# Gated delta, linear attention and state space layers with sample decoding

A Trainium2 kernel in Tile, and a series of changes to it. Each change is traced through the code, then its result is given.

The kernel runs one layer of gated delta and gated linear attention heads, then one state space layer, over 512 prompt tokens and 8 sample columns. `project_half` multiplies weights and activations, each split into a high and a low part, on the tensor engine into PSUM banks; the vector, scalar and GpSimd engines do the elementwise work. Prompt tokens go in four chunks of 128, and the state is carried from chunk to chunk in rotating tiles such as `sn`. `ssd_group` runs four times, each time over eight heads in four pairs, with decay rows read back from the DRAM scratch `ldr`. Tile orders the engines by the accesses to each tile, and the slot counts in `BUFS` and `PBUFS` decide how many tiles of a tag can be live at once.

## The inputs

The reference program's inputs, by name, type and shape:

~~~text
x_prompt: float32 [1, 512, 1024]
x_sample: float32 [8, 1, 1024]
state_gdn_conv: float32 [1, 8, 3, 3072]
state_gdn: float32 [1, 8, 8, 128, 128]
state_gla: float32 [1, 8, 4, 128, 256]
state_ssd_conv: float32 [1, 8, 3, 3072]
state_ssd: float32 [1, 8, 32, 64, 128]
e_pre_g: float32 [1, 1024]
e_post_g: float32 [1, 1024]
e_w_in: float32 [1, 1024, 7200]
e_conv_w: float32 [1, 4, 3072]
e_conv_b: float32 [1, 3072]
gdn_a_log: float32 [1, 8]
gdn_dt_bias: float32 [1, 8]
gdn_norm_g: float32 [1, 128]
gla_w_lr: float32 [1, 16, 512]
gla_b_lr: float32 [1, 512]
gla_norm_g: float32 [1, 256]
e_w_out: float32 [1, 2048, 1024]
o_pre_g: float32 [1, 1024]
o_post_g: float32 [1, 1024]
o_w_in: float32 [1, 1024, 5152]
ssd_conv_w: float32 [1, 4, 3072]
ssd_conv_b: float32 [1, 3072]
ssd_dt_bias: float32 [1, 32]
ssd_a_log: float32 [1, 32]
ssd_d: float32 [1, 32]
ssd_norm_g: float32 [1, 2048]
o_w_out: float32 [1, 2048, 1024]
~~~

## The kernel

This version passes the check below. Parts that the changes do not touch are left out, as marked.

~~~python
from contextlib import ExitStack
import concourse.bass as bass
import concourse.tile as tile
from concourse import mybir
from concourse._compat import with_exitstack
from concourse.masks import make_identity
F32 = mybir.dt.float32
F32R = mybir.dt.float32r
BF16 = mybir.dt.bfloat16
U8 = mybir.dt.uint8
AF = mybir.ActivationFunctionType
ALU = mybir.AluOpType
MULT, ADD, SUB, MIN, MAX, POW = ALU.mult, ALU.add, ALU.subtract, ALU.min, ALU.max, ALU.pow
P = 128
D = 1024
NK = D // P
TP = 512
NS = 8
T = TP + NS
HALF = (slice(0, 256), slice(256, T))
GROUPS = ((0, 1), (2, 3, 4))
C = 128
NC = TP // C
EPS = 1e-6
GH = 8
LH = 4
SH = 32
SG = 4
E_K, E_V, E_GG, E_B, E_A = 1024, 2048, 3072, 4096, 4104
E_LQ, E_LK, E_LV, E_LG, E_LR = 4112, 4624, 5136, 6160, 7184
O_X, O_B, O_C, O_DT = 2048, 4096, 4608, 5120
DKS = float(128 ** -0.5)
POOL_SPLIT = ((0, 8), (5, 8), (3, 8), (0, 8))
NXR = 2
PSET = ()
HEADN = 2
HEADT = ("dec", 2)
BG = 10
WARM = 17
AT = (2, 4, 6, 6, 7)
WEN = "dp"
STAGE = ("st", 4)
FINE = 0
SLOW = (3, 4)
SQD = ((0, 0), (1, 0), (2, 0), (3, 0))
SHARE = ((0, 0),(1,0), (2, 0), (3, 0), (4, 0)), ((0, 0), (2, 0))
LAST = (5, {7: ("dec", 2), 6: ("st",), 5: ("mix",)}), (4, {7: ("dec", 2), 6: ("st",)})
ALIAS = {}
@with_exitstack
def kernel_body(
# ... lines 51 to 60 left out
    e_post_g: bass.AP,
    e_w_in: bass.AP,
    e_conv_w: bass.AP,
    e_conv_b: bass.AP,
# ... lines 65 to 85 left out
    gla_p: bass.AP,
    ssd_conv_p: bass.AP,
    ssd_p: bass.AP,
    gdn_conv_s: bass.AP,
    gdn_s: bass.AP,
    gla_s: bass.AP,
    ssd_conv_s: bass.AP,
    ssd_s: bass.AP,
):
    nc = tc.nc
    act, dve, pool, pe = nc.scalar, nc.vector, nc.gpsimd, nc.tensor
    dma = nc.sync.dma_start
    cst = ctx.enter_context(tc.tile_pool(name="cst", bufs=1))
    wrk = ctx.enter_context(tc.tile_pool(name="wrk", bufs=1))
    drm = ctx.enter_context(tc.tile_pool(name="drm", bufs=1, space=bass.MemoryType.DRAM))
    psm = ctx.enter_context(tc.tile_pool(name="psm", bufs=1, space=bass.MemoryType.PSUM))
    BUFS = {
        "raw": 2, "w": 5, "ua": 16, "ub": 16, "kq": 8, "ap": 8, "vg": 8, "f1": 4, "pre": 3, "inv": 4, "ch": 5, "of": 4, "dec": 5, "hp": 1, "tail": 1, "kqg": 2, "sg": 2,
        "st": 2, "sb": 2, "smc": 6, "smp": 4, "sms": 9, "jk": 1, "c5": 4, "c2": 1, "jd": 1, "nss": 1, "nrs": 1, "ors": 3, "smt": 1, "s1": 3, "u1": 2, "s2": 3, "smh": 6, "sp": 2, "row": 2,
    }
    npo = [0]
    phase = [0]
    PBUFS = {"pj": 2, "po": 1, "pf": 1, "pr": 2, "px": 1, "ps": 1}
    uid = [0]
    def sb(shape, dt=F32, tag="f1"):
        uid[0] += 1
        return wrk.tile(shape, dt, name=f"{tag}_{uid[0]}", tag=tag, bufs=BUFS[tag])
    def const(shape, name, dt=F32):
        return cst.tile(shape, dt, name=name)
    def bank(tag):
        uid[0] += 1
        if tag == "po":
            tag = ("po", "pf")[npo[0] % 2 if phase[0] < 2 else 0]
            npo[0] += 1
        return psm.tile([P, 512], F32, name=f"{tag}_{uid[0]}", tag=tag, bufs=PBUFS[tag])
    def scratch(shape, name):
        return drm.tile(shape, F32, name=name)
    def c4(ap):
        return ap.rearrange("p (c t) -> p c t", c=NC)
    def bc3(ap, n):
        return ap.unsqueeze(2).to_broadcast([ap.shape[0], ap.shape[1], n])
    def tt(eng, out, a, b, op):
        eng.tensor_tensor(out, a, b, op=op)
    def stt(out, a, s, b, op0, op1):
        dve.scalar_tensor_tensor(out, a, s, b, op0=op0, op1=op1)
    def chunk(c):
        return slice(c * C, (c + 1) * C)
    def chunk_sums(out, src):
        for c in range(NC):
            dve.tensor_tensor_scan(out[:, chunk(c)], ones[0:src.shape[0], :], src[:, chunk(c)], 0.0, op0=MULT, op1=ADD)
    def load_rows(main, extra, tags, between=None):
        rows = []
        for i in range(NC + 1):
            if i == 2 and between:
                between()
            src = main[i * P:(i + 1) * P, :] if i < NC else extra
            rows.append([])
            for q in range(2):
                xt = sb([P, TP], tag=tags[2 * i + q])[0:src.shape[0], :]
                dma(xt, src[:, q * TP:(q + 1) * TP])
                rows[i].append(xt)
        return rows
    def load_w(w, row0, col0):
        raw = sb([P, NK, P], tag="raw")
        dma(raw, w[row0:row0 + D, col0:col0 + P].rearrange("(k p) c -> p k c", p=P))
        return raw
    def xblock(rows, i, k):
        return rows[i][k // 4][:, (k % 4) * P:(k % 4 + 1) * P]
    ident = const([P, P], "ident")
    make_identity(nc, ident)
    ones = const([P, P], "ones")
    pool.memset(ones, 1.0)
    warm = bank("px")
    for i in range(WARM):
        pe.matmul(warm[:, 0:P], ones, ones, start=True, stop=True)
    nhalf = const([P, 64], "nhalf")
    pool.memset(nhalf, -0.5)
    phalf = const([P, 8], "phalf")
# ... lines 164 to 168 left out
    def early():
        dma(grow, e_pre_g[0].rearrange("(t f) -> t f", f=P))
        first.append(load_w(e_w_in[0], 0, E_K))
# ... lines 172 to 193 left out
    def load_wk(w, ks, col0):
        raw = sb([P, NK, P], tag="raw")
        for h in range(2):
            src = w[ks[4 * h] * P:(ks[4 * h] + 4) * P, col0:col0 + P]
            dma(raw[:, 4 * h:4 * h + 4], src.rearrange("(k p) c -> p k c", p=P))
        return raw
# ... lines 200 to 204 left out
    PJ = ["pj", "pj"]
# ... lines 206 to 226 left out
    def project_half(wts, rhs, b):
        ps = bank(PJ[npj[0] % len(PJ)])[:, 0:HALF[b].stop - HALF[b].start]
        npj[0] += 1
        for k in range(NK):
            uh, ul = rhs[k]
            wh, wl = wts[k]
            pe.matmul(ps, wh, uh[b], start=(k == 0), stop=False)
            pe.matmul(ps, wh, ul[b], start=False, stop=False)
            i0 = pe.matmul(ps, wl, uh[b], start=False, stop=(k == NK - 1))
        lastmm[:] = [i0.ins]
        return ps
    def project(wts, rhs):
        return [project_half(wts, rhs, b) for b in range(2)]
    def split_tile(tag):
        if tag == "u":
            return sb([P, 256], F32R, tag="ua"), sb([P, T - 256], F32R, tag="ub")
        t = sb([P, T], F32R, tag=tag)
        return t[:, HALF[0]], t[:, HALF[1]]
    def tick():
        for _ in range(BG):
            if bg and next(bg[0], None) is None:
                bg.pop(0)
    def drain():
        while bg:
            if next(bg[0], None) is None:
                bg.pop(0)
    def proj(w, col0, rhs, row0=0):
        tick()
        return project(split_w(load_w(w, row0, col0)), rhs)
    def hsl(ap, b):
        return ap[:, HALF[b]]
    def rsqrt_cols(out, ssum, scale, eps):
        pool.tensor_scalar(out, ssum, scale, eps, op0=MULT, op1=ADD)
        return pool.tensor_tensor(out, out, nhalf[0:out.shape[0], 0:out.shape[1]], op=POW)
# ... lines 261 to 306 left out
    WE = {"pp": (pool, pool), "dp": (dve, pool), "dd": (dve, dve), "pd": (pool, dve)}[WEN]
# ... lines 308 to 331 left out
    def vec(nm, i=0, half=False):
        t = vhalf if half else vcol
        return t[:, voff[nm] + i:voff[nm] + i + 1]
# ... lines 335 to 390 left out
    def conv_samples(tail, cw, hp, j0, n, step, dst):
        js = slice(j0, j0 + step * (n - 1) + 1, step)
        a = sb([P, n, NS], tag="sms")
        tt(pool, a, tail[:, 3:11, js].rearrange("p b j -> p j b"), bc3(cw[:, 72:96][:, js], NS), MULT)
        tt(pool, a, a, hp[:, js, :], ADD)
        th = sb([P, n, NS], tag="sms")
        act.activation(th, a, AF.Tanh)
        tt(pool, th, th, a, MULT)
        tt(pool, dst, th, a, ADD)
    def conv_states(tail, hist, out_p, out_s):
        dma(out_s[0, :, 0:2, :], hist[0, :, 1:3, :])
        for c0, n in ((0, 3), (3, 4), (7, 4)):
            ps = bank("ps")
            pe.transpose(ps[0:n * 24, 0:P], tail[:, c0:c0 + n].rearrange("p c t -> p (c t)"), ident)
            rows = sb([n * 24, P], tag="row")
            act.activation(rows, ps[0:n * 24, 0:P], AF.Copy)
            if c0 == 0:
                dma(out_p[0, 0].rearrange("c (t f) -> (c t) f", f=P), rows)
            else:
                for c in range(n):
                    dma(out_s[0, c0 - 3 + c, 2, :].rearrange("(t f) -> t f", f=P), rows[c * 24:(c + 1) * 24, :])
    def gate(halves, g=None):
        g = g or sb([P, T], tag="vg")
        th = sb([P, T], tag="f1")
        for b in range(2) if halves else ():
            act.activation(hsl(g, b), halves[b], AF.Copy)
        act.activation(th, g, AF.Tanh, scale=0.5)
        stt(g, th, 1.0, g, ADD, MULT)
        return g
# ... lines 420 to 432 left out
    def log_sigmoid(z_, tag):
        e_ = sb([P, T], tag=tag)
        w_ = sb([P, T], tag=tag)
        stt(e_, z_, -1.0, z_, MULT, MIN)
        act.activation(e_, e_, AF.Exp)
        dve.tensor_scalar(w_, e_, 1.0, None, op0=ADD)
        stt(e_, w_, -1.0, e_, ADD, SUB)
        act.activation(w_, w_, AF.Ln)
        tt(pool, w_, w_, e_, SUB)
        stt(z_, z_, 0.0, w_, MIN, SUB)
# ... lines 443 to 543 left out
    def gdn_qk(h):
        kq[h] = sb([P, T], tag="kq"), sb([P, T], tag="kq")
        for m, col in ((0, E_K), (1, 0)):
            conv(proj(e_w_in[0], col + h * P, u0) if h + m else None, (8 if m == 0 else 0) + h, cvw[0], hpe, taile, kq[h][m])
        gdn_matrices(h)
    def gdn_blocks(h0):
        n = 64
        ub = sb([P, 32, 32], tag="st")[0:n]
# ... lines 552 to 604 left out
    def gdn_chain(heads):
        kds, vss, pos, sos, ss = [], [], [], [], [None] * len(heads)
        for h, vT, g in heads:
            ps = bank("pr")
            for c in range(NC):
                pe.transpose(ps[:, chunk(c)], kq[h][0][:, chunk(c)], ident)
            kds.append(sb([P, NC, C], tag="ch"))
            tt(dve, kds[-1], c4(ps), bc3(kdc[:, :, h], C), MULT)
            ps = bank("pr")
            for c in range(NC):
                pe.transpose(ps[:, chunk(c)], vT[:, chunk(c)], ident)
            vss.append(sb([P, NC, C], tag="ch"))
            tt(dve, vss[-1], c4(ps), bc3(sqk[:, :, h], C), MULT)
            pos.append(bank("po"))
            sos.append(sb([P, NC], tag="smc"))
        for c in range(NC):
            cs = chunk(c)
            if c:
                for i, (h, vT, g) in enumerate(heads):
                    pk = bank("pr")
                    pe.matmul(pk[:, 0:C], kq[h][0][:, cs], ss[i], start=True, stop=True)
                    stt(vss[i][:, c, :], pk[:, 0:C], neg[:, c, h:h + 1], vss[i][:, c, :], MULT, ADD)
            us = []
            for i, (h, vT, g) in enumerate(heads):
                pu = bank("pr")
                pe.matmul(pu[:, 0:C], am[h][0][:, c, :], vss[i][:, c, :], start=True, stop=True)
                us.append(sb([P, C], tag="u1"))
                act.activation(us[i], pu[:, 0:C], AF.Copy, scale=ccol[:, c, h:h + 1])
            for i, (h, vT, g) in enumerate(heads):
                pd = bank("pr")
                pe.matmul(pd[:, 0:C], kds[i][:, c, :], us[i], start=True, stop=True)
                sn = sb([P, C], tag="s1")
                if c:
                    stt(sn, ss[i], glast[:, c, h:h + 1], pd[:, 0:C], MULT, ADD)
                    pe.matmul(pos[i][:, cs], kq[h][1][:, cs], ss[i], start=True, stop=False)
                else:
                    dve.tensor_copy(sn, pd[:, 0:C])
                pe.matmul(pos[i][:, cs], am[h][1][:, c, :], us[i], start=(c == 0), stop=True)
                ss[i] = sn
                junk = sb([P, 256], BF16, tag="jk")[:, 0:C]
                act.activation(junk, pos[i][:, cs], AF.Square, accum_out=sos[i][:, c:c + 1])
        for i, (h, vT, g) in enumerate(heads):
            dma(gdn_p[0, 0, h], ss[i])
            r = sb([P, NC], tag="smc")
            stt(r, sos[i], 1.0 / 128.0, oeps[:, :, h], MULT, ADD)
            tt(pool, r, r, nhalf[:, 0:NC], POW)
            on = sb([P, NC, C], tag="ch")
            tt(dve, on, c4(pos[i]), bc3(r, C), MULT)
            pt = bank("pr")
            for c in range(NC):
                pe.transpose(pt[:, chunk(c)], on[:, c, :], ident)
            of = sb([P, T], tag="of")
            stt(of[:, 0:TP], pt, vec("gdng", 0, True), g[:, 0:TP], MULT, MULT)
            if h < 6:
                dma(odr[h], of[:, 0:TP])
            else:
                kept[h] = of
    def gdn_samples(h0):
        hs = slice(h0, h0 + 4)
        n = 4 * NS
        kv, qv = skq[:, hs, :, 0], skq[:, hs, :, 1]
        for j0, dst in ((8, kv), (0, qv), (16, svg[:, 0, hs])):
            conv_samples(taile, cvw[0], hpe, j0 + h0, 4, 1, dst)
        sq = sb([P, 3, 4, NS], tag="sms")
        tt(pool, sq[:, 0], kv, kv, MULT)
        tt(pool, sq[:, 1], qv, qv, MULT)
        tt(pool, sq[:, 2], kv, qv, MULT)
        ps = bank("ps")
        pe.matmul(ps[:, 0:3 * n], ones, sq.rearrange("p a h b -> p (a h b)"), start=True, stop=True)
        rk = sb([P, 3, 4, NS], tag="sms")
        act.activation(rk.rearrange("p a h b -> p (a h b)"), ps[:, 0:3 * n], AF.Copy)
        r_k = rk[:, 0].rearrange("p h b -> p (h b)")
        rsqrt_cols(r_k, r_k, 1.0, EPS)
        dve.tensor_scalar(rk[:, 1], rk[:, 1], EPS * P, EPS * EPS * P, op0=MULT, op1=ADD)
        tt(dve, rk[:, 2], rk[:, 2], rk[:, 0], MULT)
        kn = sb([P, 4, NS], tag="sms")
        tt(dve, kn, kv, rk[:, 0], MULT)
        er = sb([P, 4, NS], tag="sms")
        tt(dve, er, seg[:, hs], rk[:, 0], MULT)
        oo = sb([P, 4, NS], tag="sms")
        kqw = skq[:, hs].rearrange("p h b m -> p (h b m)")
        for h in range(h0, h0 + 4):
            j = h - h0
            w0 = min(16 * j, 32)
            st = sb([P, NS, C], tag="st")
            dma(st, state_gdn[0, :, h].rearrange("b d e -> d b e"))
            ps = bank("ps")
# ... lines 692 to 757 left out
    def gla_head(h, dec):
# ... lines 759 to 776 left out
        for b in range(2):
            act.activation(hsl(q_, b), hv[b], AF.Copy, scale=DKS)
        tt(dve, q_, q_, e1, MULT)
        hv = proj(e_w_in[0], E_LK + h * P, u0)
        for b in range(2):
            act.activation(hsl(k_, b), hv[b], AF.Copy)
        tt(dve, k_, k_, e2, MULT)
        pool.tensor_copy(sg[:, 0], q_[:, TP:T])
        pool.tensor_copy(sg[:, 1], k_[:, TP:T])
        ps = bank("pr")
        for c in range(NC):
            pe.transpose(ps[:, chunk(c)], k_[:, chunk(c)], ident)
        kt = sb([P, NC, C], tag="ch")
        act.activation(kt, c4(ps), AF.Copy)
        ps = bank("pr")
        for c in range(NC):
            pe.matmul(ps[:, chunk(c)], k_[:, chunk(c)], q_[:, chunk(c)], start=True, stop=True)
        pm = sb([P, NC, C], tag="ch")
        pool.memset(pm, 0.0)
        dve.copy_predicated(pm, tri8.unsqueeze(1).to_broadcast([P, NC, P]), c4(ps))
        so = sb([P, NC], tag="smc")
        s_ = None
        pos = []
        for c in range(NC):
            cs = chunk(c)
            if c % 2 == 0:
                pos.append(bank("po"))
            po = pos[-1][:, (c % 2) * 256:(c % 2) * 256 + 256]
            if c:
                sp = sb([P, 256], tag="sp")
                act.activation(sp, s_, AF.Copy, scale=em[:, c:c + 1])
            pd = bank("pr")
            for s in range(2):
                es = slice(s * P, (s + 1) * P)
                pe.matmul(pd[:, es], kt[:, c, :], vtok[s][:, c, :], start=True, stop=True)
            sn = sb([P, 256], tag="s2")
            act.activation(sn, pd[:, 0:256], AF.Copy, scale=el[:, c:c + 1])
            if c:
                stt(sn, s_, al[:, c:c + 1], sn, MULT, ADD)
            for s in range(2):
                es = slice(s * P, (s + 1) * P)
                pe.matmul(po[:, es], pm[:, c, :], vtok[s][:, c, :], start=True, stop=(c == 0))
                if c:
                    pe.matmul(po[:, es], q_[:, cs], sp[:, es], start=False, stop=True)
            s_ = sn
            junk = sb([P, 256], BF16, tag="jk")
            act.activation(junk, po, AF.Square, accum_out=so[:, c:c + 1])
        dma(gla_p[0, 0, h], s_)
        r = sb([P, NC], tag="smc")
        rsqrt_cols(r, so, 1.0 / 256.0, EPS)
        on = [sb([P, NC, C], tag="ch") for _ in range(2)]
        for g in range(2):
            for s in range(2):
                tt(dve, on[s][:, 2 * g:2 * g + 2, :], pos[g].rearrange("p (c s e) -> p c s e", c=2, s=2)[:, :, s, :],
                   bc3(r[:, 2 * g:2 * g + 2], C), MULT)
        for s in range(2):
            g = gate(proj(e_w_in[0], E_LG + h * 256 + s * P, u0))
            pool.tensor_copy(sg[:, 4 + s], g[:, TP:T])
            pt = bank("pr")
            for c in range(NC):
                pe.transpose(pt[:, chunk(c)], on[s][:, c, :], ident)
            of = sb([P, T], tag="of")[:, 0:TP]
            stt(of, pt, vec("glag", s, True), g[:, 0:TP], MULT, MULT)
            dma(odr[8 + 2 * h + s], of)
        ps = bank("ps")
        for s in range(2):
            pe.transpose(ps[0:NS, s * P:(s + 1) * P], sg[:, 2 + s], ident)
        vr = sb([NS, 256], tag="row")
        act.activation(vr, ps[0:NS, 0:256], AF.Copy)
        vd = scratch([NS, 256], f"vd{h}")
        dma(vd, vr)
        qs = sb([P, 2, NS], tag="sms")
        tt(pool, qs[:, 0], sg[:, 0], las, MULT)
        tt(pool, qs[:, 1], sg[:, 0], sg[:, 1], MULT)
        ps = bank("ps")
        pe.matmul(ps[:, 0:NS], ones, qs[:, 1], start=True, stop=True)
        qk = sb([P, NS], tag="sms")
        act.activation(qk, ps[:, 0:NS], AF.Copy)
        pq = bank("ps")
        for hb in range(2):
            b0 = hb * 4
            st = sb([P, 4, 256], tag="st")
            dma(st, state_gla[0, b0:b0 + 4, h].rearrange("b d e -> d b e"))
            for b in range(4):
                pe.matmul(pq[b * 32:b * 32 + 32, hb * 256:hb * 256 + 256],
                          qs[:, 0, b0 + b:b0 + b + 1].to_broadcast([P, 32]), st[:, b, :], start=True, stop=True)
            vb = sb([P, 4, 256], tag="sb")
            dma(vb, vd[b0:b0 + 4].unsqueeze(0).to_broadcast([P, 4, 256]))
            for b in range(4):
                act.activation(st[:, b, :], st[:, b, :], AF.Copy, scale=las[:, b0 + b:b0 + b + 1])
                stt(st[:, b, :], vb[:, b, :], sg[:, 1, b0 + b:b0 + b + 1], st[:, b, :], MULT, ADD)
            dma(gla_s[0, b0:b0 + 4, h].rearrange("b d e -> d b e"), st)
        os_ = sb([P, 2, NS], tag="sms")
        rows = sb([P, TP], tag="sb")
        act.activation(rows, pq, AF.Copy)
# ... lines 872 to 874 left out
        act.activation(os_.rearrange("p s (r b) -> p r s b", r=2), pq.rearrange("p (r s b x) -> p r s b x", r=2, s=2, x=32)[:, :, :, :, 0], AF.Copy)
        qv = sb([P, 2, NS], tag="sms")
        tt(pool, qv, sg[:, 2:4], qk.unsqueeze(1).to_broadcast([P, 2, NS]), MULT)
        tt(pool, os_, os_, qv, ADD)
        sq = sb([P, 2, NS], tag="sms")
# ... lines 880 to 888 left out
        tt(pool, osm[:, 8 + 2 * h:10 + 2 * h], os_, bc3(vhalf[:, voff["glag"]:voff["glag"] + 2], NS), MULT)
    def gdn_pair(h0):
        heads = []
        for h in (h0, h0 + 1):
            vT = sb([P, T], tag="vg")
            g = conv_gate(e_w_in[0], (E_V + h * P, E_GG + h * P), u0, 16 + h, cvw[0], hpe, taile, vT, h == GH - 1)
            pool.tensor_copy(svg[:, 1, h], g[:, TP:T])
            heads.append((h, vT, g))
        gdn_chain(heads)
    def gdn_front(w):
        for h in range(4 * w, 4 * w + 4):
            if h == 4 * w + 2:
                dec = gla_decay(2 * w)
            gdn_qk(h)
        bg.append(gdn_blocks(4 * w))
        gla_head(2 * w, dec)
        drain()
# ... lines 906 to 920 left out
    lastsp = []
    def load_rhs(dr, smp, ks, tags, stage, m):
        rhs = [(split_tile(tags[j][0]), split_tile(tags[j][1])) for j in range(NK)]
        for b in range(2):
# ... lines 925 to 944 left out
        return rhs
    def out_project(w, dr, smp, ks, gname, rtags, ptags, mid, add, ltags, share, last, done):
        late, lates = last
        part = []
# ... lines 949 to 962 left out
        def column_sums(ps, at, src, b):
            for c in GROUPS[b]:
                n = P if c < NC else NS
                pe.matmul(ps[0:n, at + c:at + c + 1], src[:, c * P:c * P + n], ones[:, 0:1], start=True, stop=True)
        def parts_of(b):
            return ((P, slice(2 * b, 2 * b + 2)), (NS, slice(NC, NC + 1)))[0:1 + b]
# ... lines 969 to 1016 left out
    def next_layer(b, rows, low):
        for c in GROUPS[b]:
            n = P if c < NC else NS
            nrm[c][0] = low[c]
            for q in range(2):
                dma(hdr[c * P:c * P + n, q * TP:(q + 1) * TP], rows[c][q])
        turn(b, rows)
    RT = ["pre"] * 3 + ["inv"] * 4 + ["of"] * 3
    nrm = [[None, None] for c in range(NC + 1)]
    turns = []
    def turn(b, rows):
        if not turns:
            for c in range(NC + 1):
                n = P if c < NC else NS
                nrm[c][1] = sb([P, TP], tag="ap")[0:n, :]
            turns.append(norm_turn(rows, nrm, lambda k: vec("opre", k), ["u"] * (NK - 1) + ["smt"]))
        turns[0][1](b)
    hpo = []
    def after_gdn():
        gdn_samples(4)
        conv_states(taile, state_gdn_conv, gdn_conv_p, gdn_conv_s)
        hpo.append(conv_history(state_ssd_conv, cvw[1], "hpo"))
# ... lines 1039 to 1053 left out
    for b in range(2):
        for i in range(3):
            ph = project_half(wts[i], u1, b)
            if i == 0:
                dve.tensor_scalar(hsl(z2, b), ph, gsc[:, 2:3], -1.0, op0=ADD, op1=MULT)
# ... lines 1059 to 1061 left out
    sd = sb([P, T], tag="ch")
    ea1 = const([P, 1], "ea1")
    with tc.issue_after(i1.ins):
        act.activation(ea1, gsc[:, 3:4], AF.Exp)
    pool.memset(sd, 0.0)
    dve.tensor_scalar(sd[0:32, :], z2[0:32, :], -1.0, None, op0=MULT)
    dve.tensor_scalar(za[0:32, :], z2[0:32, :], ea1[0:32, :], None, op0=MULT)
    chunk_sums(sd[32:64, 0:TP], za[0:32, 0:TP])
    act.activation(sd[32:64, TP:T], za[0:32, TP:T], AF.Exp)
    ldr = scratch([SH, TP], "ldr")
    dma(ldr, sd[32:64, 0:TP])
    s2d = scratch([2, 2, 16, NS], "s2d")
    for m in range(2):
        for hh in range(2):
            dma(s2d[hh, m], sd[m * 32 + hh:m * 32 + 32:2, TP:T])
    lay1 = sb([P, TP], tag="c2")
    sc2 = lay1[:, 256:512].rearrange("p (m j b) -> p m j b", m=2, j=16)
    for hh in range(2):
        dma(sc2[hh * 64:(hh + 1) * 64], s2d[hh].unsqueeze(0).to_broadcast([64, 2, 16, NS]))
    ps = bank("pr")
    for c in range(NC):
        pe.transpose(ps[:, chunk(c)], sd[:, chunk(c)], ident)
    dtl = lay1[:, 0:256].rearrange("p (c h) -> p c h", c=NC)
    act.activation(dtl, c4(ps)[:, :, 0:64], AF.Copy)
    lamc = dtl[:, :, 32:64]
    ps = bank("pr")
    pe.matmul(ps[:, 0:256], last1, dtl.rearrange("p c h -> p (c h)"), start=True, stop=True)
    pv = ps[:, 0:256].rearrange("p (c h) -> p c h", c=NC)[:, :, 32:64]
    slast = sb([P, NC, SH], tag="c5")
    xdc = sb([P, NC, SH], tag="c5")
    act.activation(slast, pv, AF.Exp)
    tt(dve, xdc, pv, lamc, SUB)
    act.activation(xdc, xdc, AF.Exp)
    tailo = sb([P, 11, 24], tag="tail")
    ysm = sb([P, 16, NS], tag="c5")
    zsm = sb([P, 16, NS], tag="c5")
    def sample_norm(g):
        gs = slice(4 * g - 4, 4 * g + 4)
        tt(pool, ysm[:, gs], ysm[:, gs], zsm[:, gs], MULT)
        sq = sb([P, 2, 4, NS], tag="sms")
        yv = ysm[:, gs].rearrange("p (g j) b -> p g j b", g=2)
        tt(pool, sq, yv, yv, MULT)
        sr = sb([P, 2, NS], tag="sms")
        dve.reduce_sum(sr, sq.rearrange("p g j b -> p g b j"), axis=mybir.AxisListType.X)
        ps = bank("ps")
        pe.matmul(ps[:, 0:16], ones, sr.rearrange("p g b -> p (g b)"), start=True, stop=True)
        rr = sb([P, 16], tag="sms")
        dve.tensor_scalar(rr, ps[:, 0:16], 0.25 / 512.0, EPS, op0=MULT, op1=ADD)
        tt(pool, rr, rr, nhalf[:, 0:16], POW)
        tt(pool, yv, yv, rr.rearrange("p (g b) -> p g b", g=2).unsqueeze(2).to_broadcast([P, 2, 4, NS]), MULT)
        v0 = voff["ssdg"] + 4 * g - 4
        tt(pool, ysm[:, gs], ysm[:, gs], bc3(vhalf[:, v0:v0 + 8], NS), MULT)
    left = []
    def ssd_group(g):
        bcm = [sb([P, T], tag="kq") for _ in range(2)]
        for m, col in ((0, O_B), (1, O_C)):
            conv(proj(o_w_in[0], col + g * P, u1) if g else None, 16 + 4 * m + g, cvw[1], hpo, tailo, bcm[m])
        b_, c_ = bcm
        ps = bank("pr")
        for c in range(NC):
            pe.transpose(ps[:, chunk(c)], b_[:, chunk(c)], ident)
        btk = sb([P, NC, C], tag="kqg")
        act.activation(btk, c4(ps), AF.Copy)
        ps = bank("po")
        for c in range(NC):
            pe.matmul(ps[:, chunk(c)], b_[:, chunk(c)], c_[:, chunk(c)], start=True, stop=True)
        cbm = sb([P, NC, C], tag="kqg")
        tt(dve, cbm, c4(ps), tri, MULT)
        bcs = sb([P, 2, NS], tag="sms")
        conv_samples(tailo, cvw[1], hpo, 16 + g, 2, 4, bcs)
        ps = bank("ps")
        for m in range(2):
            pe.transpose(ps[0:NS, m * P:(m + 1) * P], bcs[:, m], ident)
        br = sb([NS, 256], tag="row")
        act.activation(br, ps[0:NS, 0:256], AF.Copy)
        bd = scratch([2, NS, P], f"bd{g}")
        for m in range(2):
            dma(bd[m], br[:, m * P:(m + 1) * P])
        bcb = [[sb([P, 4, P], tag="inv") for _ in range(2)] for _ in range(2)]
        for m in range(2):
            for q in range(2):
                dma(bcb[m][q], bd[m:m + 1, 4 * q:4 * q + 4].to_broadcast([P, 4, P]))
        bc = sb([P, NS], tag="sms")
        tt(pool, bc, bcs[:, 0], bcs[:, 1], MULT)
        ps = bank("ps")
        pe.matmul(ps[:, 0:NS], ones, bc, start=True, stop=True)
        bcv = sb([P, NS], tag="smh")
        act.activation(bcv, ps[:, 0:NS], AF.Copy)
        xds = sb([P, 4, NS], tag="smh")
        ysr = sb([P, 4, NS], tag="smh")
        def sample_x(p):
            gs = slice(4 * g + 2 * p, 4 * g + 2 * p + 2)
            xs = sb([P, 2, NS], tag="sms")
            conv_samples(tailo, cvw[1], hpo, gs.start, 2, 1, xs)
            xd_ = xds[:, 2 * p:2 * p + 2]
            tt(pool, xd_, xs, sc2[:, 0, gs], MULT)
            tt(pool, xs, xs, bc3(dcol[:, gs], NS), MULT)
            xb = sb([P, 2, NS], tag="sms")
            tt(pool, xb, xd_, bcv.unsqueeze(1).to_broadcast([P, 2, NS]), MULT)
            tt(pool, ysm[:, gs], xs, xb, ADD)
        def sample_state(j):
            pr = 4 * g + j
            st = sb([P, NS, P], tag="st")
            dma(st, state_ssd[0, :, 2 * pr:2 * pr + 2].rearrange("b h p n -> (h p) b n"))
            tmp = sb([P, NS, P], tag="sb")
            for q in range(2):
                tt(pool, tmp[:, 4 * q:4 * q + 4], bcb[1][q], st[:, 4 * q:4 * q + 4], MULT)
            dve.reduce_sum(ysr[:, j], tmp, axis=mybir.AxisListType.X)
            tmp = sb([P, NS, P], tag="sb")
            for q in range(2):
                tt(pool, tmp[:, 4 * q:4 * q + 4], bcb[0][q], bc3(xds[:, j, 4 * q:4 * q + 4], P), MULT)
            for b in range(NS):
                act.activation(st[:, b], st[:, b], AF.Copy, scale=sc2[:, 1, pr, b:b + 1])
            tt(dve, st, st, tmp, ADD)
            dma(ssd_s[0, :, 2 * pr:2 * pr + 2].rearrange("b h p n -> (h p) b n"), st)
            if j == 3:
                gs = slice(4 * g, 4 * g + 4)
                ya = sb([P, 4, NS], tag="sms")
                tt(pool, ya, ysr, sc2[:, 1, gs], MULT)
                tt(pool, ysm[:, gs], ysm[:, gs], ya, ADD)
                if g % 2 == 1:
                    sample_norm(g)
        def samples(j):
            if g < SG - 1:
                sample_state(j)
            else:
                left.append(lambda: sample_state(j))
        yt, xd, gts = [], [], []
        for j in range(4):
            pr = 4 * g + j
            h0 = 2 * pr
            x_ = sb([P, T], tag="kq")
            gt = conv_gate(o_w_in[0], (O_X + pr * P, pr * P), u1, pr, cvw[1], hpo, tailo, x_, pr == 15)
            pool.tensor_copy(zsm[:, pr], gt[:, TP:T])
            gts.append(gt)
            if j % 2 == 1:
                sample_x(j // 2)
            if j > 1:
                samples(j - 2)
            ps = bank("pr")
            for c in range(NC):
                pe.transpose(ps[:, chunk(c)], x_[:, chunk(c)], ident)
            sh = [P, NC, 2, 64]
            xdt = sb([P, NC, 2, 64], tag="ch")
            px = ps.rearrange("p (c h e) -> p c h e", c=NC, h=2)
            na = 4 if j == 3 else 0
            for c in range(na):
                for hh in range(2):
                    act.activation(xdt[:, c, hh], px[:, c, hh], AF.Copy, scale=dtl[:, c, h0 + hh:h0 + hh + 1])
            if na < NC:
                tt(dve, xdt[:, na:], px[:, na:], dtl[:, na:, h0:h0 + 2].unsqueeze(3).to_broadcast([P, NC - na, 2, 64]), MULT)
            xd.append(sb([P, NC, P], tag="ap"))
            tt(pool, xd[j].rearrange("p c (h e) -> p c h e", h=2), xdt,
               xdc[:, :, h0:h0 + 2].unsqueeze(3).to_broadcast(sh), MULT)
            po = bank("po")
            rbs = []
            for hh in range(2):
                h = h0 + hh
                rb = sb([P, TP], tag="dec")
                rbs.append(rb)
                dma(rb, ldr[h:h + 1, :].to_broadcast([P, TP]))
                for c in range(NC):
                    act.activation(rb[:, chunk(c)], rb[:, chunk(c)], AF.Relu, scale=-1.0, bias=lamc[:, c, h:h + 1])
                act.activation(rb, rb, AF.Exp, scale=-1.0)
                tt(dve, c4(rb), c4(rb), cbm, MULT)
            for c in range(NC):
                for hh in range(2):
                    pe.matmul(po[hh * 64:hh * 64 + 64, chunk(c)], xdt[:, c, hh, :], rbs[hh][:, chunk(c)], start=True, stop=True)
            yt.append(sb([P, T], tag="of"))
            y = yt[j][:, 0:TP]
            stt(y, x_[:, 0:TP], dcol[:, pr:pr + 1], po, MULT, ADD)
        for j in (2, 3):
            samples(j)
        hs = []
        s_ = None
        h0 = 8 * g
        for c in range(NC):
            ps = bank("pr")
            for j in range(4):
                pe.matmul(ps[:, j * P:(j + 1) * P], btk[:, c, :], xd[j][:, c, :], start=True, stop=True)
            sn = sb([P, 512], tag="ap")
            if c:
                sh = [P, 8, 64]
                tt(pool, sn.rearrange("p (h e) -> p h e", h=8), s_.rearrange("p (h e) -> p h e", h=8),
                   slast[:, c, h0:h0 + 8].unsqueeze(2).to_broadcast(sh), MULT)
                tt(dve, sn, sn, ps, ADD)
            else:
# ... lines 1249 to 1252 left out
        for j in range(4):
            pe.transpose(ps[:, j * P:(j + 1) * P], s_[:, j * P:(j + 1) * P], ident)
        so = sb([P, 4, P], tag="ch")
        act.activation(so, ps.rearrange("p (j n) -> p j n", j=4), AF.Copy)
        dma(ssd_p[0, 0, h0:h0 + 8].rearrange("(j h) p n -> (h p) j n", h=2), so)
        acc = sb([P, TP], tag="ch")
        for j in range(4):
# ... lines 1260 to 1263 left out
            for hh in range(2):
                dma(el[hh * 64:hh * 64 + 64, :], ldr[2 * pr + hh:2 * pr + hh + 1, :].to_broadcast([64, TP]))
            act.activation(el, el, AF.Exp)
            pi = bank(("po", "pr")[j % 2])
            for c in range(1, NC):
                pe.matmul(pi[:, chunk(c)], hs[c - 1][:, j * P:(j + 1) * P], c_[:, chunk(c)], start=True, stop=True)
            tt(dve, pi[:, C:TP], pi[:, C:TP], el[:, C:TP], MULT)
            tt(dve, y[:, C:TP], y[:, C:TP], pi[:, C:TP], ADD)
            tt(pool if j == 3 else dve, y, y, gt[:, 0:TP], MULT)
            if j == 0:
                act.activation(acc, y, AF.Square)
            else:
                sq = sb([P, TP], tag="ch")
                act.activation(sq, y, AF.Square)
                tt(pool, acc, acc, sq, ADD)
        ps = bank("ps")
        for c in range(NC):
            pe.matmul(ps[:, c:c + 1], acc[:, chunk(c)], ones[:, 0:1], start=True, stop=True)
        rc = sb([P, NC], tag="smc")
        dve.tensor_scalar(rc, ps[:, 0:NC], 0.25 / 512.0, EPS, op0=MULT, op1=ADD)
        tt(pool, rc, rc, nhalf[:, 0:NC], POW)
        dg = sb([P, NC, C], tag="dec")
        tt(dve, dg, ident.unsqueeze(1).to_broadcast([P, NC, C]), bc3(rc, C), MULT)
        rs = bank("ps")
        for c in range(NC):
            pe.matmul(rs[:, chunk(c)], ones, dg[:, c, :], start=True, stop=True)
        for j in range(4):
            y = yt[j][:, 0:TP]
            stt(y, y, vec("ssdg", 4 * g + j, True), rs, MULT, MULT)
            if g < SG - 1:
                dma(ydr[4 * g + j], y)
            else:
                kept[4 * g + j] = yt[j]
    ydr = scratch([16, P, TP], "ydr")
    for g in range(SG):
        ssd_group(g)
    def after_ssd():
        for f in left:
            f()
        conv_states(tailo, state_ssd_conv, ssd_conv_p, ssd_conv_s)
    def finish(b, rows, low):
        for c in GROUPS[b]:
            dst = y_prompt[0, c * P:(c + 1) * P, :] if c < NC else y_sample[:, 0, :]
            for q in range(2):
                dma(dst[:, q * TP:(q + 1) * TP], rows[c][q])
    phase[0] = 1
    out_project(o_w_out[0], ydr, ysm, (range(NK), range(NK, 2 * NK)), "opost",
                ([("u", "u")] * NK, [("kq", "ap")] * NK), ["vg"] * NK,
                after_ssd, lambda: load_rows(hdr[0:TP], hdr[TP:T], RT), ["vg"] * 4 + ["of"], SHARE[1], LAST[1], finish)
_INS = [
    "x_prompt", "x_sample", "state_gdn_conv", "state_gdn", "state_gla", "state_ssd_conv", "state_ssd",
    "e_pre_g", "e_post_g", "e_w_in", "e_conv_w", "e_conv_b", "gdn_a_log", "gdn_dt_bias", "gdn_norm_g",
    "gla_w_lr", "gla_b_lr", "gla_norm_g", "e_w_out", "o_pre_g", "o_post_g", "o_w_in", "ssd_conv_w", "ssd_conv_b",
    "ssd_dt_bias", "ssd_a_log", "ssd_d", "ssd_norm_g", "o_w_out",
]
_OUTS = [
# ... lines 1320 to 1323 left out
def kernel(**inputs):
# ... lines 1325 to 1331 left out
    for name in _INS:
        a = _np.ascontiguousarray(inputs[name])
        arrays[f"in_{name}_dram"] = a
        args.append(nc.dram_tensor(f"in_{name}_dram", a.shape, _mybir.dt.from_np(a.dtype), kind="ExternalInput").ap())
    for i, shape in enumerate(_OUTS):
        args.append(nc.dram_tensor(f"out_{i}_dram", shape, F32, kind="ExternalOutput").ap())
# ... lines 1338 to 1342 left out
~~~

## The check

Each version is built for the chip and then run in the instruction-level simulator with its race detector on. The run must end, and the outputs must be finite and agree with the reference within bounds. A version can fail by a data race (a PSUM bank conflict among them), a semaphore race, a deadlock, NaN or inf, wrong values, a read of memory that it has not written, or a refusal by the build. The simulator fills memory that was never written with NaN and refuses most reads of bytes that still belong to an earlier tile. Tile gives a tile its slot at its first write; tiles of one tag take their slots in the order in which the code first writes them, while other ready work may be reordered; a deadlock over slots is found when the kernel is built.

## Change 1, to the kernel above

This one passes the check and is taken as given; later changes start from it.

~~~diff
--- before.py
+++ after.py
@@ -114,6 +114,10 @@
         return cst.tile(shape, dt, name=name)
     def bank(tag):
         uid[0] += 1
+        if tag == "ps" and phase[0] == 2:
+            tag = "pr"
+        if tag == "pc":
+            tag = "ps"
         if tag == "po":
             tag = ("po", "pf")[npo[0] % 2 if phase[0] < 2 else 0]
             npo[0] += 1
@@ -1092,6 +1096,9 @@
     act.activation(slast, pv, AF.Exp)
     tt(dve, xdc, pv, lamc, SUB)
     act.activation(xdc, xdc, AF.Exp)
+    xdl = const([P, NC, 8], "xdl")
+    tt(pool, xdl.rearrange("p c (g h) -> p c g h", g=SG), xdc.rearrange("p c (g h) -> p c g h", g=SG)[:, :, :, 6:8],
+       dtl[:, :, 0:32].rearrange("p c (g h) -> p c g h", g=SG)[:, :, :, 6:8], MULT)
     tailo = sb([P, 11, 24], tag="tail")
     ysm = sb([P, 16, NS], tag="c5")
     zsm = sb([P, 16, NS], tag="c5")
@@ -1122,11 +1129,10 @@
             pe.transpose(ps[:, chunk(c)], b_[:, chunk(c)], ident)
         btk = sb([P, NC, C], tag="kqg")
         act.activation(btk, c4(ps), AF.Copy)
-        ps = bank("po")
-        for c in range(NC):
-            pe.matmul(ps[:, chunk(c)], b_[:, chunk(c)], c_[:, chunk(c)], start=True, stop=True)
-        cbm = sb([P, NC, C], tag="kqg")
-        tt(dve, cbm, c4(ps), tri, MULT)
+        cbm = c4(bank("pc"))
+        for c in range(NC):
+            pe.matmul(cbm[:, c, :], b_[:, chunk(c)], c_[:, chunk(c)], start=True, stop=True)
+        tt(dve, cbm, cbm, tri, MULT)
         bcs = sb([P, 2, NS], tag="sms")
         conv_samples(tailo, cvw[1], hpo, 16 + g, 2, 4, bcs)
         ps = bank("ps")
@@ -1211,8 +1217,12 @@
             if na < NC:
                 tt(dve, xdt[:, na:], px[:, na:], dtl[:, na:, h0:h0 + 2].unsqueeze(3).to_broadcast([P, NC - na, 2, 64]), MULT)
             xd.append(sb([P, NC, P], tag="ap"))
-            tt(pool, xd[j].rearrange("p c (h e) -> p c h e", h=2), xdt,
-               xdc[:, :, h0:h0 + 2].unsqueeze(3).to_broadcast(sh), MULT)
+            if j == 3:
+                tt(dve, xd[j].rearrange("p c (h e) -> p c h e", h=2), px,
+                   xdl[:, :, 2 * g:2 * g + 2].unsqueeze(3).to_broadcast(sh), MULT)
+            else:
+                tt(pool, xd[j].rearrange("p c (h e) -> p c h e", h=2), xdt,
+                   xdc[:, :, h0:h0 + 2].unsqueeze(3).to_broadcast(sh), MULT)
             po = bank("po")
             rbs = []
             for hh in range(2):
~~~

## Change 2, on top of change 1

~~~diff
--- before.py
+++ after.py
@@ -101,7 +101,7 @@
     psm = ctx.enter_context(tc.tile_pool(name="psm", bufs=1, space=bass.MemoryType.PSUM))
     BUFS = {
         "raw": 2, "w": 5, "ua": 16, "ub": 16, "kq": 8, "ap": 8, "vg": 8, "f1": 4, "pre": 3, "inv": 4, "ch": 5, "of": 4, "dec": 5, "hp": 1, "tail": 1, "kqg": 2, "sg": 2,
-        "st": 2, "sb": 2, "smc": 6, "smp": 4, "sms": 9, "jk": 1, "c5": 4, "c2": 1, "jd": 1, "nss": 1, "nrs": 1, "ors": 3, "smt": 1, "s1": 3, "u1": 2, "s2": 3, "smh": 6, "sp": 2, "row": 2,
+        "st": 2, "sb": 2, "smc": 6, "smp": 4, "sms": 9, "jk": 1, "c5": 5, "c2": 1, "jd": 1, "nss": 1, "nrs": 1, "ors": 3, "smt": 1, "s1": 3, "u1": 2, "s2": 3, "smh": 6, "sp": 2, "row": 2,
     }
     npo = [0]
     phase = [0]
@@ -1096,6 +1096,8 @@
     act.activation(slast, pv, AF.Exp)
     tt(dve, xdc, pv, lamc, SUB)
     act.activation(xdc, xdc, AF.Exp)
+    nlam = sb([P, NC, SH], tag="c5")
+    act.activation(nlam, lamc, AF.Copy, scale=-1.0)
     xdl = const([P, NC, 8], "xdl")
     tt(pool, xdl.rearrange("p c (g h) -> p c g h", g=SG), xdc.rearrange("p c (g h) -> p c g h", g=SG)[:, :, :, 6:8],
        dtl[:, :, 0:32].rearrange("p c (g h) -> p c g h", g=SG)[:, :, :, 6:8], MULT)
@@ -1231,9 +1233,8 @@
                 rbs.append(rb)
                 dma(rb, ldr[h:h + 1, :].to_broadcast([P, TP]))
                 for c in range(NC):
-                    act.activation(rb[:, chunk(c)], rb[:, chunk(c)], AF.Relu, scale=-1.0, bias=lamc[:, c, h:h + 1])
-                act.activation(rb, rb, AF.Exp, scale=-1.0)
-                tt(dve, c4(rb), c4(rb), cbm, MULT)
+                    act.activation(rb[:, chunk(c)], rb[:, chunk(c)], AF.Exp, bias=nlam[:, c, h:h + 1])
+                stt(c4(rb), c4(rb), 1.0, cbm, MIN, MULT)
             for c in range(NC):
                 for hh in range(2):
                     pe.matmul(po[hh * 64:hh * 64 + 64, chunk(c)], xdt[:, c, hh, :], rbs[hh][:, chunk(c)], start=True, stop=True)
@@ -1294,7 +1295,7 @@
         tt(pool, rc, rc, nhalf[:, 0:NC], POW)
         dg = sb([P, NC, C], tag="dec")
         tt(dve, dg, ident.unsqueeze(1).to_broadcast([P, NC, C]), bc3(rc, C), MULT)
-        rs = bank("ps")
+        rs = bank("po")
         for c in range(NC):
             pe.matmul(rs[:, chunk(c)], ones, dg[:, c, :], start=True, stop=True)
         for j in range(4):
~~~

The change replaces the Relu and Exp pair on `rb` by one Exp with bias `nlam` and a MIN with 1.0, gives tag `c5` a fifth buffer, and moves `rs` to `po`. Two things are to be checked: whether the clipped product with `cbm` is finite and equals the earlier one at every position, and whether every `c5` tile has a slot at its first write.

`ldr` holds the running sums of `za` for each chunk, so column t of `rb[:, chunk(c)]` is the sum at t. `nlam` on partition s is minus the sum at s. The activation writes exp(sum(t) − sum(s)) over the whole 128 by 128 square. Both (s, t) and (t, s) lie in it, so one triangle has positive exponents.

The replaced Relu cut these to zero before Exp; MIN acts one instruction later, when Exp has already stored its result in `rb`. Towards the corner 127 steps of `z2` times `ea1` add up. A mean step of 0.70 passes 88.7, where fp32 exp becomes inf, and no printed line limits the step, since `ea1` is itself an Exp of an input column. So `rb` holds inf, which the check counts. By the arithmetic alone the product would not change: MIN gives 1.0 there, the value of the old pair.

`c5` has five slots for `slast`, `xdc`, `nlam`, `zsm` and `ysm`, so every one finds a slot. The version fails on the inf in `rb`.

Verdict: it produces NaN or inf.

Result: the version produced NaN or inf.

~~~text
NonfiniteError: dt.float32@dec_1659_9202_set:[[512, 128], [1, 128]]_acted has 38 nonfinite elements, 0.23193359375%
~~~

## Change 3, on top of change 1

~~~diff
--- before.py
+++ after.py
@@ -1217,12 +1217,8 @@
             if na < NC:
                 tt(dve, xdt[:, na:], px[:, na:], dtl[:, na:, h0:h0 + 2].unsqueeze(3).to_broadcast([P, NC - na, 2, 64]), MULT)
             xd.append(sb([P, NC, P], tag="ap"))
-            if j == 3:
-                tt(dve, xd[j].rearrange("p c (h e) -> p c h e", h=2), px,
-                   xdl[:, :, 2 * g:2 * g + 2].unsqueeze(3).to_broadcast(sh), MULT)
-            else:
-                tt(pool, xd[j].rearrange("p c (h e) -> p c h e", h=2), xdt,
-                   xdc[:, :, h0:h0 + 2].unsqueeze(3).to_broadcast(sh), MULT)
+            tt(pool, xd[j].rearrange("p c (h e) -> p c h e", h=2), xdt,
+               xdc[:, :, h0:h0 + 2].unsqueeze(3).to_broadcast(sh), MULT)
             po = bank("po")
             rbs = []
             for hh in range(2):
@@ -1294,7 +1290,7 @@
         tt(pool, rc, rc, nhalf[:, 0:NC], POW)
         dg = sb([P, NC, C], tag="dec")
         tt(dve, dg, ident.unsqueeze(1).to_broadcast([P, NC, C]), bc3(rc, C), MULT)
-        rs = bank("ps")
+        rs = bank("po")
         for c in range(NC):
             pe.matmul(rs[:, chunk(c)], ones, dg[:, c, :], start=True, stop=True)
         for j in range(4):
~~~

The change forms every `xd[j]`, `xd[3]` included, from `xdt` and `xdc` on `pool`, leaves the computation of `xdl` in place, and moves `rs` from `ps` to `po`. Two things are to be checked: whether `rs` can take the `po` bank without waiting on work that itself waits for `rs`, and whether `xdt` is fully written and still held when `pool` reads it for `xd[3]`.

`bank("po")` gives tag `po` or `pf`, one bank each, and `po` alone when `phase[0]` is 2. The printed lines of a group request four `po` tiles, two `pi` tiles (j = 0 and 2), then `rs`. Each `po` is read by the `stt` that forms `y`, each `pi` by the ADD into `y`. `rs` needs `dg`, `dg` needs `rc`, and `rc` needs `acc`, which sums the squares of all four `y` after those reads. So the bank is free before `rs` is written. Its readers, four `stt` lines, need only `y` and a `vec` column; the next group's `po` waits for them, and they wait for nothing in that group.

For j = 3, `na` is 4, so 4 × 2 activations of 64 columns write all 512 columns of `xdt` before `pool` reads it. A group's four `xdt` fit the 5 slots of `ch`, and each is kept until `pool` and the `po` matmuls have read it. `xdt` and `xdc` lie in SBUF, as GpSimd requires. `xdt` times `xdc` is, up to rounding, the product that `px` times `xdl` gave, and the unread `xdl` has its own place in `cst`.

Verdict: it passes the check.

Result: the version passed the check.

## Change 4, on top of change 1

~~~diff
--- before.py
+++ after.py
@@ -1096,6 +1096,8 @@
     act.activation(slast, pv, AF.Exp)
     tt(dve, xdc, pv, lamc, SUB)
     act.activation(xdc, xdc, AF.Exp)
+    nlam = sb([P, NC, SH], tag="c5")
+    act.activation(nlam, lamc, AF.Copy, scale=-1.0)
     xdl = const([P, NC, 8], "xdl")
     tt(pool, xdl.rearrange("p c (g h) -> p c g h", g=SG), xdc.rearrange("p c (g h) -> p c g h", g=SG)[:, :, :, 6:8],
        dtl[:, :, 0:32].rearrange("p c (g h) -> p c g h", g=SG)[:, :, :, 6:8], MULT)
@@ -1231,9 +1233,8 @@
                 rbs.append(rb)
                 dma(rb, ldr[h:h + 1, :].to_broadcast([P, TP]))
                 for c in range(NC):
-                    act.activation(rb[:, chunk(c)], rb[:, chunk(c)], AF.Relu, scale=-1.0, bias=lamc[:, c, h:h + 1])
-                act.activation(rb, rb, AF.Exp, scale=-1.0)
-                tt(dve, c4(rb), c4(rb), cbm, MULT)
+                    act.activation(rb[:, chunk(c)], rb[:, chunk(c)], AF.Exp, bias=nlam[:, c, h:h + 1])
+                stt(c4(rb), c4(rb), 1.0, cbm, MIN, MULT)
             for c in range(NC):
                 for hh in range(2):
                     pe.matmul(po[hh * 64:hh * 64 + 64, chunk(c)], xdt[:, c, hh, :], rbs[hh][:, chunk(c)], start=True, stop=True)
@@ -1294,7 +1295,7 @@
         tt(pool, rc, rc, nhalf[:, 0:NC], POW)
         dg = sb([P, NC, C], tag="dec")
         tt(dve, dg, ident.unsqueeze(1).to_broadcast([P, NC, C]), bc3(rc, C), MULT)
-        rs = bank("ps")
+        rs = bank("po")
         for c in range(NC):
             pe.matmul(rs[:, chunk(c)], ones, dg[:, c, :], start=True, stop=True)
         for j in range(4):
~~~

The change replaces the Relu and Exp pair on `rb` by one Exp with bias `nlam`, a new tile of tag `c5`, followed by a MIN with 1.0, and moves `rs` to `po`. Two things are to be checked: whether the clipped product with `cbm` is finite and equals the earlier one at every position, and whether every `c5` tile can get a slot at its first write.

`rb` now receives exp of the sum at column t minus the sum at partition s, and MIN comes in the next instruction. No printed line limits the positive exponents, so inf stored in `rb` is a second fault. Only a run meets it, while slots are settled when the kernel is built.

Tag `c5` has 4 slots. First writes come in the order `slast`, `xdc`, `nlam`, `zsm` (j = 0), then `ysm` in `sample_x` (j = 1). The first three have their last readers at g = 3; `zsm` is read in `sample_norm`, together with `ysm`. So `ysm` waits.

`sample_norm(1)` needs `ysm`, so its `bank("ps")` tile is never written. The later `bank("ps")` for `rc` has the same tag and stays behind it, so `dg` is never written. `rb` shares tag `dec` with `dg`, so g = 2 gets no `rb`. `bank` turns `ps` into `pr` when `phase[0]` is 2, which a line left out would set. Then the `bank("pr")` tiles of the state loop at g = 1 stay behind too, `so` and `acc` of g = 1 are never written, and the `xdt` of g = 2, later in tag `ch`, are not written either. Without that mapping `acc` keeps a `ch` slot and the four `xdt` of g = 2, waiting for `po`, fill the rest, 1 + 4 = 5. Either way, at g = 3 neither `xdt` nor `rb` is written, so no `c5` slot returns.

Verdict: it deadlocks.

Result: the version deadlocked.

~~~text
DeadlockException: Deadlock detected!
Tile c5_1589_8815 (needed by I-9191, InstTensorTensor from kernel.py::132) is waiting for a slot of tag 'c5' of pool 'wrk' (bufs=4); all of that tag's slots are held by c5_1585_8805, c5_1586_8806, c5_1587_8810, c5_1590_8816.
Tile pre_1914_10817 (needed by I-10818, InstDMACopy from kernel.py::1276) is waiting for a slot of tag 'pre' of pool 'wrk' (bufs=3); all of that tag's slots are held by pre_1906_10777, pre_1908_10789, pre_1911_10803.
Tile st_2017_11509 (needed by I-11510, InstDMACopy from kernel.py::1173) is waiting for a slot of tag 'st' of pool 'wrk' (bufs=2); all of that tag's slots are held by st_1884_10684, st_1887_10703.
[cut]
~~~
